# A change to a kernel

A Trainium2 kernel in raw Bass. Each change is traced through the code before it is run; then its result is given, and at the end why.

## The inputs

From the reference program:

~~~python
D_MODEL = 1024
BATCH = 1
SEQ = 256
DEPTH = 1
SB_WIDTH = D_MODEL // 2
SB_HEAD_DIM = 64
SB_HEADS = SB_WIDTH // SB_HEAD_DIM
SB_BLOCK = 128
HGRN_WIDTH = D_MODEL // 2
HGRN_HEAD_DIM = 128
HGRN_HEADS = HGRN_WIDTH // HGRN_HEAD_DIM
HGRN_CHUNK = 64
N_EXPERTS = 32
TOP_K = 4
D_FF = D_MODEL
SWIGLU_ALPHA = 1.702
SWIGLU_LIMIT = 7.0
EXPERT_BLOCK = 128
DEEPNORM_ALPHA = (2 * DEPTH) ** 0.25
DEEPNORM_BETA = (8 * DEPTH) ** -0.25
LN_EPS = 1e-5
RMS_EPS = 1e-6
IN_SPLITS = (SB_WIDTH, SB_WIDTH, SB_WIDTH, HGRN_WIDTH, HGRN_WIDTH, HGRN_WIDTH, HGRN_WIDTH, D_MODEL, D_MODEL)
IN_WIDTH = sum(IN_SPLITS)
GRID_W = 64
HEAD_DIM = 64
NA_HEADS = D_MODEL // 256
NA_WIDTH = NA_HEADS * HEAD_DIM
NA_KR_MAX = 8
NA_KC = 16
MLA_HEADS = D_MODEL // 128
MLA_NOPE = 64
MLA_ROPE = 32
MLA_V = 64
MLA_Q_RANK = 384
MLA_KV_RANK = 256
MLA_WIDTH = MLA_HEADS * MLA_V
ROPE_THETA = 10000.0
Q_BLOCK = 128
CONV_WIDTH = D_MODEL // 4
CONV_K = 3
D_MIX = NA_WIDTH + MLA_WIDTH + CONV_WIDTH
EPS = 1e-6
def setup_inputs(seed=0):
    out = dict(first_inputs(seed))
    for name, value in second_inputs(seed + 1).items():
        if name != "x":
            out[name + "_2"] = value
    return out
def setup_inputs(seed=0):
    import zlib
    import numpy as np
    out = dict(_drawn_inputs(seed))
    spreads = {}
    factors = {'hgrn_lb_logits': 8.0,
     'hgrn_norm_g': 6.514,
     'router_b': 6.779,
     'expert_b_up': 8.0,
     'expert_b_down': 8.0,
     'norm1_g_2': 3.602,
     'norm2_g_2': 3.8,
     'na_q_g_2': 8.0,
     'na_k_g_2': 8.0,
     'na_rpb_2': 8.0,
     'mla_q_a_g_2': 8.0,
     'mla_kv_a_g_2': 4.115,
     'mla_qn_g_2': 8.0,
     'mla_kn_g_2': 8.0,
     'mla_qr_g_2': 8.0,
     'mla_kr_g_2': 8.0,
     'conv_b_2': 64.0,
     'out_norm_g_2': 3.978}
    for name, (base, spread) in spreads.items():
        noise = np.random.default_rng([zlib.crc32(name.encode()), seed]).standard_normal(out[name].shape)
        drawn = base * np.exp(spread * noise) if base else spread * noise
        out[name] = __import__('jax').numpy.asarray(drawn.astype(out[name].dtype))
    for name, factor in factors.items():
        out[name] = (out[name] * factor).astype(out[name].dtype)
    return out
~~~

## The kernel

This version passes the check below. Parts that the changes do not touch are left out, as marked.

~~~python
from contextlib import ExitStack
import numpy as np
import concourse.bass as bass
from concourse import mybir
F32 = mybir.dt.float32
I32 = mybir.dt.int32
U32 = mybir.dt.uint32
R32 = mybir.dt.float32r
ALU = mybir.AluOpType
ACT = mybir.ActivationFunctionType
AX = mybir.AxisListType
P = 128
T = 256
TT = T // P
D = 1024
KD = D // P
CH = 256
# ... lines 18 to 26 left out
E = 32
# ... lines 28 to 32 left out
PER = 12
# ... lines 34 to 37 left out
PAIR = 2 * CHUNKS
# ... lines 39 to 42 left out
UP_CHUNKS = 4
NA = 4
# ... lines 45 to 67 left out
    def link(ins):
        c[1] += 1
        ins.then_inc(c[0], 1)
        eng.wait_ge(c[0], c[1])
# ... lines 72 to 74 left out
    def link(ins):
        c[0] += 1
        assert c[0] <= per
        ins.then_inc(sem, 1)
        eng.wait_ge(sem, base + c[0])
# ... lines 80 to 107 left out
SPLITS = [("in", i, half) for i in range(N_IN) for half in range(2)]
S_BRANCH = len(SPLITS)
SPLITS += [("branch", c, half) for c in (2, 3) for half in range(2)]
S_OUT = len(SPLITS)
# ... lines 112 to 151 left out
PROJ = (1, 2, 3, 4, 8, 9, 10, 11)
BLOCKS = (0, 2, 4, 6, 1, 3, 5, 7)
# ... lines 154 to 157 left out
L_OUT = 12
# ... lines 159 to 185 left out
def high_half(nc, k, act, n):
# ... lines 187 to 192 left out
    if n >= 4:
        act.wait_ge(k.half_used, n - 3)
# ... lines 195 to 206 left out
S_ALL = len(SPLITS)
PASSES = ((0, 0), (0, 1), (1, 0))
# ... lines 209 to 215 left out
        last = nc.tensor.matmul(k.ps[g:g + 32, 7, :].rearrange("p (s n) -> p s n", s=2),
                                k.cwin[:, q, 31 - pair:63 - pair], w[:, :, q, :], start=(pair == 0 and q < 4),
                                stop=(pair == N_ADA - 1 and q >= 4), skip_group_check=True)
# ... lines 219 to 222 left out
        last = nc.tensor.matmul(k.ps[:, 6, m * 32:(m + 1) * 32], k.ada_acc[:, m * P:(m + 1) * P], k.pick[:, :],
                                start=True, stop=True)
    last.then_inc(k.ada_summed, 1)
def load_last(k, sp, lo, hi):
    for i in range(lo, min(hi, N_LAST)):
        src, kt, n = k.last[i]
        if i >= len(LATE):
            sp.wait_ge(k.last_used, i - len(LATE) + 1)
# ... lines 231 to 247 left out
def transpose_tokens(nc, k, out, x, first, n, wait=None):
# ... lines 249 to 262 left out
def first_mix(nc, k, a):
    sem = k.sem
    rows_in, consts, x_in2 = sem("rows_in"), sem("consts"), sem("x_in_2")
    xT_done, x_high, x_low, half_used, evac = sem("xT_done"), k.x_high, k.x_low, k.half_used, k.evac
# ... lines 267 to 269 left out
    o_done, o_copied, on_ready, turned = (sem(n) for n in ("hg_out", "hg_copied", "hg_normed", "hg_turned"))
# ... lines 271 to 276 left out
    small = k.small
    ss, root, rs = small[:, 0:8], small[:, 8:16], small[:, 16:24]
# ... lines 279 to 283 left out
    with k.ctx_block("first_mix") as blk:
# ... lines 285 to 331 left out
        def _(pe):
# ... lines 333 to 349 left out
            def z(g):
# ... lines 351 to 354 left out
                for b in range(2):
# ... lines 356 to 358 left out
                    last = nc.tensor.matmul(k.ps[:, bank, T:T + P], key[:, P:T], q[:, P:T], start=False, stop=False,
                                            skip_group_check=True)
                last.then_inc(z_done, 1)
            def keep_sums(g):
                pe.wait_ge(lk_ready, g + 1)
                for b in range(2):
                    bank, lk = pair[g % 2][b], k.lk[g % 2]
                    nc.tensor.matmul(k.ps[:, bank, 0:T], k.tri[:, :], lk[:, b, 0:T], start=False, stop=False,
                                     skip_group_check=True)
                    nc.tensor.matmul(k.ps[:, bank, P:T], k.ones[:, :], lk[:, b, T:T + P], start=False, stop=False,
                                     skip_group_check=True)
                    last = nc.tensor.matmul(k.ps[:, bank, T:T + P], k.tri[:, :], lk[:, b, T:T + P], start=False, stop=True,
                                            skip_group_check=True)
# ... lines 372 to 394 left out
            def first_half(half):
                w = [v[:, half, :].rearrange("p (q c) -> p q c", c=CH) for v in (k.whi1, k.wlo1)]
                xs = (k.xhi, k.xlo)
# ... lines 398 to 407 left out
                last.then_inc(half_used, 1)
            def chunk_half(i, half):
# ... lines 410 to 413 left out
                xs = (k.xhi, k.xlo)
# ... lines 415 to 425 left out
                last.then_inc(half_used, 1)
# ... lines 427 to 434 left out
            for i in range(N_IN):
                for half in range(2):
# ... lines 437 to 466 left out
                    if at == (20, 1):
                        pe.wait_ge(on_ready, 1)
                        pe.wait_ge(o_evac, 3)
                        transpose_tokens(nc, k, k.flat[:, 1536:2560], k.on, 0, HEADS).then_inc(turned, 1)
# ... lines 471 to 473 left out
        def _(act):
            def evacuate(i):
                act.wait_ge(half_used, 2 * i + 2)
# ... lines 477 to 498 left out
            def decays(h):
                act.wait_ge(diff, h + 1)
                nc.scalar.activation(k.X[h % 2], k.X[h % 2], ACT.Exp).then_inc(expd, 1)
            def logs(g):
# ... lines 503 to 506 left out
                nc.scalar.activation(el, el, ACT.Ln, bias=1.0).then_inc(l_ready, 1)
# ... lines 508 to 531 left out
            for i in range(N_IN):
# ... lines 533 to 548 left out
                if i == 18:
                    act.wait_ge(sums, 1)
                    nc.scalar.activation(root, ss, ACT.Sqrt, bias=k.eps[:, 1:2], scale=1.0 / P).then_inc(roots, 1)
# ... lines 552 to 560 left out
        def _(dve):
# ... lines 562 to 707 left out
            dve.wait_ge(turned, 1)
# ... lines 709 to 733 left out
def fill(nc, k, bank, moving, n):
    for _ in range(n):
        nc.tensor.matmul(k.ps[:, bank, 0:moving.shape[-1]], k.ident[:, :], moving, start=True, stop=True)
def branches(nc, k, a):
    sem = k.sem
    merged, out_done, h_ready, hT_last = (sem(n) for n in ("merged", "out_tile", "h_ready", "hT_last"))
    var, root, hT_done, hT_ready = k.ln_var, k.ln_root, k.turned, k.hT_ready
# ... lines 741 to 744 left out
    gates, m, hT, xs = k.gates, k.xT, k.hT1, (k.xhi, k.xlo)
# ... lines 746 to 748 left out
    with k.ctx_block("branches") as blk:
        @blk.sync
        def _(sp):
# ... lines 752 to 755 left out
            sp.wait_ge(k.w_low1, S_OUT)
# ... lines 757 to 763 left out
            for c in (1, 2):
                sp.wait_ge(k.w_low1, S_OUT + 4 * c)
# ... lines 766 to 770 left out
        def _(pe):
# ... lines 772 to 796 left out
            for c in (2, 3):
                for half in range(2):
# ... lines 799 to 806 left out
                    last.then_inc(k.half_used, 1)
# ... lines 808 to 818 left out
            for n in range(S_OUT, S_OUT + 4):
                pe.wait_ge(k.x_low, X_M + SPLITS[n][2])
                out_half(n, range(TT)).then_inc(k.half_used, 1)
# ... lines 822 to 849 left out
        def _(act):
# ... lines 851 to 857 left out
            act.dma_start(k.g1, a["ln1_g"][0:1, :].to_broadcast([P, D])).then_inc(k.ln_in, 16)
            act.dma_start(k.b1, a["ln1_b"][0:1, :].to_broadcast([P, D])).then_inc(k.ln_in, 16)
            act_copy(nc, xs[0][:, 0:4, :], k.hgT).then_inc(k.x_high, 1)
            for n in range(S_BRANCH, S_OUT):
                high_half(nc, k, act, n)
            for n, row in enumerate((GATE1, GATE2)):
                for m in range(KD):
                    ins = nc.scalar.activation(k.diag[n][:, m * P:(m + 1) * P], k.ident[:, :], ACT.Copy,
                                               scale=k.mod[:, row + m:row + m + 1])
# ... lines 867 to 873 left out
            for t in range(TT):
                act.wait_ge(var, t + 1)
                nc.scalar.activation(k.root[:, t:t + 1], k.mv[:, t, 1:2], ACT.Sqrt, bias=k.eps[:, 0:1]).then_inc(root, 1)
# ... lines 877 to 879 left out
            for t in range(TT):
                act.wait_ge(negmax, t + 1)
                nc.scalar.activation(ex[:, t, :], lg[:, t, :], ACT.Exp, bias=k.small[:, t:t + 1]).then_inc(expd, 1)
# ... lines 883 to 920 left out
        def _(dve):
# ... lines 922 to 933 left out
            for c in range(2):
                f = k.flat[:, 2048 + c * 1024:2048 + (c + 1) * 1024].rearrange("p (m t) -> p m t", t=T)
                g = gates[:, 8 + 4 * c:12 + 4 * c, :]
                dve.wait_ge(k.half_used, S_BRANCH + 2 * c + 2)
# ... lines 938 to 953 left out
            def normed(t):
                nc.vector.bn_aggr(k.mv[:, t, :], k.stats[:, t, :, :]).then_inc(var, 1)
                dve.wait_ge(var, t + 1)
                dve.wait_ge(root, t + 1)
# ... lines 958 to 964 left out
            def top(t):
# ... lines 966 to 968 left out
                nc.vector.tensor_scalar(k.small[:, t:t + 1], m8[:, t, 0:1], -1.0, None, ALU.mult).then_inc(negmax, 1)
# ... lines 970 to 974 left out
            dve.wait_ge(k.half_used, S_OUT + 4)
# ... lines 976 to 991 left out
            nc.vector.tensor_tensor(k.gate[:, :, :], ex[:, :, :], bc(k.small[:, 4:6], 2, E), ALU.mult).then_inc(gate_ready, 1)
# ... lines 993 to 1030 left out
def experts(nc, k, a):
# ... lines 1032 to 1040 left out
    up, down, turned, rows, seT = k.ps[:, 0:2, :], k.ps[:, 2, :], k.ps[:, 3:5, :], k.ps[:, 5:7, :], k.ps[:, 7, 0:T]
# ... lines 1042 to 1047 left out
    with k.ctx_block("experts") as blk:
        @blk.sync
        def _(sp):
            sp.dma_start(k.b_dn[:, :], a["expert_b_down"][0]).then_inc(k.bias_in, 16)
            extra = extra_rounds(sp)
            def refill(first, done, lo, hi):
                for i in range(lo, hi):
                    sp.wait_ge(used, done + 2 * (i - PLACES + 1))
# ... lines 1056 to 1067 left out
            done = extra * (E * PER)
            sp.wait_ge(used, done + place_free(EXTRA))
# ... lines 1070 to 1073 left out
            for i, slot in enumerate(LATE):
                src, kt, cols = k.last[i]
                sp.wait_ge(used, done + slot_free(slot))
                sp.dma_start(slot_last(k, i, kt, cols), src).then_inc(k.last_in[i], 16)
        @blk.tensor
        def _(pe):
# ... lines 1080 to 1089 left out
            def up_weights(r, turn, at, n, h):
                for q in range(KD):
                    if q % 2 == 0:
                        chunk = expert_arrived(k, pe, r, turn, at * PAIR + h * UP_CHUNKS + q // 2)
                    w = chunk[:, (q % 2) * 2048:(q % 2 + 1) * 2048]
                    for u in range(2):
                        for a2 in range(2):
                            c = a2 * 1024 + u * 512
                            last = nc.tensor.matmul(up[a2 * CAP:(a2 + 1) * CAP, u, :], k.xg[:, q, h * CAP:(h + 1) * CAP],
                                                    w[:, c:c + 512], start=(q == 0), stop=(q == KD - 1),
                                                    skip_group_check=True)
# ... lines 1101 to 1108 left out
            def down_weights(r, turn, at, n, h, halves=(0, 1)):
# ... lines 1110 to 1112 left out
                for j in (2 * v + w for v in halves for w in range(2)):
                    if j % 2 == 0:
                        chunk = expert_arrived(k, pe, r, turn, at * PAIR + 2 * UP_CHUNKS + 2 * h + j // 2)
                    w = chunk[:, (j % 2) * 2048:(j % 2 + 1) * 2048]
                    for kk in range(2):
                        m = 2 * j + kk
                        for a2 in range(2):
                            c = kk * D + a2 * 512
                            last = nc.tensor.matmul(down[a2 * CAP:(a2 + 1) * CAP, :], k.act[:, h, m % 4, m // 4, :],
                                                    w[:, c:c + 512], start=(m == 0), stop=(m == KF - 1),
                                                    skip_group_check=True)
# ... lines 1124 to 1195 left out
        def _(dve):
# ... lines 1197 to 1204 left out
            nc.vector.tensor_copy(k.rounds[:, :], k.small[:, 12:13]).then_inc(k.rounds_ready, 1)
# ... lines 1206 to 1253 left out
def second_mix(nc, k, a):
    sem = k.sem
    x_ready, rms_ready, xn_ready = (sem(n) for n in ("x2_ready", "x2_rms", "xn_ready"))
# ... lines 1257 to 1266 left out
    x2, xn, hT, acc = k.h, k.xn, k.hT2, k.acc
# ... lines 1268 to 1272 left out
    xs, ws = (k.xhi2, k.xlo2), (k.whi2, k.wlo2)
    def half_done(eng, n):
        if n % 2:
            eng.wait_ge(k.last_used, PROJ[n // 2] + 1)
        else:
            eng.wait_ge(k.half_used, S_OUT + 4 + n // 2 + 1)
    with k.ctx_block("second_mix") as blk:
# ... lines 1280 to 1283 left out
        def _(pe):
            def projection(i):
# ... lines 1286 to 1291 left out
                last.then_inc(k.last_used, 1)
            def half_projection(i, half):
# ... lines 1294 to 1298 left out
                pe.wait_ge(k.w_low1, S_ALL + n + 1)
                w = [v[:, n % 3, 0:4 * cols].rearrange("p (q c) -> p q c", c=cols) for v in ws]
                for j in range(2):
                    for q in range(4):
                        for u, v in PASSES:
# ... lines 1304 to 1310 left out
                            last = nc.tensor.matmul(out, left, right, start=(j == kq == u == v == 0),
                                                    stop=(j == 1 and kq == KD - 1 and u == 1), skip_group_check=True)
                last.then_inc(k.last_used if half else k.half_used, 1)
# ... lines 1314 to 1327 left out
            fill(nc, k, 4, k.gB[:, 0, 0:512], 5)
            for t in range(TT):
                pe.wait_ge(xn_ready, t + 1)
                for m in range(KD):
                    last = nc.tensor.transpose(k.flat[:, 2048 + t * D + m * P:2048 + t * D + (m + 1) * P],
                                               xn[:, t, m * P:(m + 1) * P], k.ident[:, :])
                last.then_inc(xnT_done, 1)
            pe.wait_ge(bm_out, 2)
            fill(nc, k, 3, k.gB[:, 0, 0:512], 2)
# ... lines 1337 to 1345 left out
            for c in range(2):
# ... lines 1347 to 1351 left out
                last.then_inc(k.last_used, 1)
# ... lines 1353 to 1359 left out
            last.then_inc(k.last_used, 1)
# ... lines 1361 to 1414 left out
            for i in range(heads):
                if i + 2 < heads:
                    scores(i + 2)
                if i == heads - 1:
                    fill(nc, k, 7, k.gB[:, 0, 0:512], 1)
# ... lines 1420 to 1433 left out
            fill(nc, k, 0, k.gB[:, 0, 0:256], 1)
        @blk.scalar
        def _(act):
            link = chain(k, act, "act")
            def high(n):
                i, half = PROJ[n // 2], n % 2
# ... lines 1440 to 1446 left out
            link(nc.scalar.activation(k.root[:, :], k.eps[:, :], ACT.Sqrt))
            for t in range(TT):
                act.wait_ge(var_ready, t + 3)
                nc.scalar.activation(k.root[:, t:t + 1], k.mv[:, t, 1:2], ACT.Sqrt, bias=k.eps[:, 0:1])\
# ... lines 1451 to 1455 left out
            for t in range(TT):
                act.wait_ge(x_ready, t + 1)
                link(nc.scalar.activation(xn[:, t, :], x2[:, t, :], ACT.Square, accum_out=k.small[:, 2 + t:3 + t]))
                nc.scalar.activation(k.small[:, 4 + t:5 + t], k.small[:, 2 + t:3 + t], ACT.Sqrt, bias=k.eps[:, 1:2],
                                     scale=1.0 / D).then_inc(rms_ready, 1)
                high(t + 1)
            def square_roots(n, parts):
                act.wait_ge(sums, n + 1)
                for lo, hi, width in parts:
                    ins = nc.scalar.activation(k.sroot[:, lo:hi], ss[:, lo:hi], ACT.Sqrt, bias=k.eps[:, 1:2],
                                               scale=1.0 / width)
                ins.then_inc(roots, 1)
            for t in range(TT):
                act.wait_ge(xnT_done, t + 5)
                for m in range(4, KD):
                    at = 2048 + t * D + m * P
                    ins = nc.scalar.activation(hT[:, m, t * P:(t + 1) * P], k.flat[:, at:at + P], ACT.Identity,
                                               bias=k.mod[:, SHIFT1 + m:SHIFT1 + m + 1], scale=k.ada[:, m:m + 1])
                ins.then_inc(hT_ready, 1)
            def evacuate(i):
                act.wait_ge(k.last_used, i + 1)
# ... lines 1477 to 1486 left out
            for half in range(2):
                s = slice(4 * half, 4 * half + 4)
                act_copy(nc, xs[0][:, s, :], hT[:, s, :]).then_inc(k.x_high, 1)
# ... lines 1490 to 1503 left out
            for c in range(2):
                act.wait_ge(k.last_used, L_UQ + c + 1)
# ... lines 1506 to 1508 left out
            act.wait_ge(k.last_used, L_UKV + 1)
            for t in range(TT):
                act_copy(nc, kv[:, t, :], k.flat[:, 2048 + t * D:2048 + (t + 1) * D]).then_inc(q_evac, 1)
            high(10)
            square_roots(3, ((0, 16, 64), (16, 32, 32), (32, 48, 64)))
            def exps(i):
# ... lines 1515 to 1517 left out
                for t in range(TT):
                    src = k.sB[:, i % 2, t, :] if i < NA else k.ps[:, i % 3, t * T:(t + 1) * T]
                    ins = nc.scalar.activation(k.e[:, i % 2, t, :], src, ACT.Exp, bias=k.nmax[:, i, t:t + 1],
                                               scale=1.0 if i < NA else mscale, accum_out=k.den[:, i, t:t + 1])
# ... lines 1522 to 1535 left out
            nc.scalar.activation(k.k96T[0:96, :, :].rearrange("p h t -> p (h t)"), k.flat[0:96, 2048:4096], ACT.Copy,
                                 scale=k.cols[0:96, ROWS["k96"]:ROWS["k96"] + 1]).then_inc(kT_ready, 1)
# ... lines 1538 to 1541 left out
            nc.scalar.activation(k.q96T[0:96, :, :].rearrange("p h t -> p (h t)"), k.flat[0:96, 2048:4096], ACT.Copy,
                                 scale=k.cols[0:96, ROWS["q96"]:ROWS["q96"] + 1]).then_inc(qT_ready, 1)
# ... lines 1544 to 1554 left out
        def _(pool):
# ... lines 1556 to 1559 left out
            for half in range(2):
                v = k.bm[half * GW:(half + 1) * GW, :, :, :].rearrange("p t h (j w) -> p (t h j) w", w=GW)
                left, right = v[:, :, 0:GW - KC], v[:, :, KC:GW]
                link(nc.gpsimd.affine_select(out=left, in_=left, compare_op=ALU.is_ge, fill=BIG, base=KC // 2,
                                             pattern=[[0, TT * NA * 4], [1, GW - KC]], channel_multiplier=-1))
                ins = nc.gpsimd.affine_select(out=right, in_=right, compare_op=ALU.is_ge, fill=BIG,
# ... lines 1566 to 1588 left out
        def _(dve):
# ... lines 1590 to 1597 left out
            for t in range(TT):
                dve.wait_ge(root_ready, t + 3)
                link(nc.vector.reciprocal(k.rstd[:, t:t + 1], k.root[:, t:t + 1]))
# ... lines 1601 to 1605 left out
            for t in range(TT):
                dve.wait_ge(rms_ready, t + 1)
                link(nc.vector.reciprocal(k.small[:, t:t + 1], k.small[:, 4 + t:5 + t]))
                nc.vector.tensor_scalar(xn[:, t, :], x2[:, t, :], k.small[:, t:t + 1], None, ALU.mult).then_inc(xn_ready, 1)
            for t in range(TT):
                dve.wait_ge(xnT_done, t + 5)
                for m in range(4):
                    at = 2048 + t * D + m * P
# ... lines 1614 to 1621 left out
            def reciprocal(n, lo, hi):
                dve.wait_ge(roots, n + 1)
                link(nc.vector.reciprocal(rs[:, lo:hi], k.sroot[:, lo:hi]))
            def low(n):
                i, half = PROJ[n // 2], n % 2
                cols = k.last[i][2]
                at = slice(4 * half * cols, 4 * (half + 1) * cols)
                dve.wait_ge(k.w_high1, S_ALL + n + 1)
                nc.vector.tensor_tensor(ws[1][:, n % 3, 0:4 * cols], k.ring[:, LATE[i % len(LATE)], at],
                                        ws[0][:, n % 3, 0:4 * cols].bitcast(F32), ALU.subtract).then_inc(k.w_low1, 1)
            for half in range(2):
                s = slice(4 * half, 4 * half + 4)
                dve.wait_ge(k.x_high, X_H2 + half)
                nc.vector.tensor_tensor(xs[1][:, s, :], hT[:, s, :], xs[0][:, s, :].bitcast(F32), ALU.subtract)\
# ... lines 1636 to 1643 left out
            for lo, hi, at in parts:
                ins = nc.vector.tensor_reduce(ss[:, at:at + TT], sq[:, :, lo:hi], AX.X, ALU.add)
            ins.then_inc(sums, 1)
            low(7)
            reciprocal(1, 16, 22)
# ... lines 1649 to 1667 left out
            for t in range(TT):
                ins = nc.vector.tensor_reduce(ss[:, t * 8:(t + 1) * 8], sq[:, t, 0:512].rearrange("p (g n) -> p g n", n=64),
                                              AX.X, ALU.add)
            ins.then_inc(sums, 1)
            reciprocal(2, 0, 16)
# ... lines 1673 to 1680 left out
            for t in range(TT):
                v = sq[:, t, 0:768].rearrange("p (h n) -> p h n", n=96)
                nc.vector.tensor_reduce(ss[:, t * 8:(t + 1) * 8], v[:, :, 0:64], AX.X, ALU.add)
                ins = nc.vector.tensor_reduce(ss[:, 16 + t * 8:16 + (t + 1) * 8], v[:, :, 64:96], AX.X, ALU.add)
# ... lines 1685 to 1690 left out
            for t in range(TT):
                ins = nc.vector.tensor_reduce(ss[:, 32 + t * 8:32 + (t + 1) * 8],
                                              sq[:, t, 768:1280].rearrange("p (h n) -> p h n", n=64), AX.X, ALU.add)
# ... lines 1694 to 1696 left out
            reciprocal(3, 0, 48)
# ... lines 1698 to 1733 left out
            def maxima(i):
# ... lines 1735 to 1741 left out
                link(nc.vector.tensor_reduce(k.small[:, 0:TT], src, AX.X, ALU.max))
                nc.vector.tensor_scalar(k.nmax[:, i, :], k.small[:, 0:TT], -1.0 if i < NA else -mscale, None, ALU.mult)\
                    .then_inc(m_ready, 1)
            def out(i):
                dve.wait_ge(o_done, i + 1)
                link(nc.vector.reciprocal(k.rden[:, i, :], k.den[:, i, :]))
# ... lines 1748 to 1766 left out
def split_matmul(nc, out, stationary, moving, start, stop):
    for n, (i, j) in enumerate(PASSES):
        last = nc.tensor.matmul(out, stationary[i], moving[j], start=start and n == 0, stop=stop and n == 2)
    return last
def mix_sums(nc, k, link, lo, hi):
    v, sq = (x[:, :, :].rearrange("p t (g n) -> p t g n", n=64)[:, :, lo:hi] for x in (k.mixed, k.mixsq))
    link(nc.vector.tensor_tensor(sq, v, v, ALU.mult))
    for t in range(TT):
        last = nc.vector.tensor_reduce(k.ss[:, t * 16 + lo:t * 16 + hi], sq[:, t], AX.X, ALU.add)
    return last
def output(nc, k, a, y):
    sem = k.sem
    mn, mt, xs = (sem(n) for n in ("mix_normed", "mix_turned", "x3_added"))
    rroot, xn_ready, xt = sem("x3_rms"), sem("x3_normed"), sem("x3_turned")
    w_high, w_low, h_high, h_low, m_high, m_low = (sem(n) for n in (
        "w_high", "w_low", "h_high", "h_low", "mlp_high", "mlp_low"))
    half_high, half_low = sem("gu_half_high"), sem("gu_half_low")
    x3_sq, x3_sum, mlp_done = sem("x3_squares"), sem("x3_sum"), sem("mlp_done")
    g_sum = sem("gate_sum")
    sig, a_ready, stored, y_ready = sem("gate_sigmoid"), sem("mlp_ready"), sem("stored"), sem("y_out")
    x, xn, mixed, hT = k.h, k.xn, k.mixed, k.hraw
    g = mixed[:, :, :].rearrange("p t (g n) -> p (t g) n", n=64)
    with k.ctx_block("output") as blk:
        @blk.sync
        def _(sp):
            load_last(k, sp, L_OUT + len(LATE), N_LAST)
            for half in range(2):
                for t in range(TT):
                    sp.wait_ge(y_ready, half * 2 + t + 1)
                    sp.dma_start(y[0, t * P:(t + 1) * P, half * 512:(half + 1) * 512],
                                 xn[:, t, half * 512:(half + 1) * 512]).then_inc(stored, 16)
            sp.wait_ge(stored, 64)
        @blk.tensor
        def _(pe):
            def chunk(i):
                pe.wait_ge(w_high, i - L_OUT + 1)
# ... lines 1803 to 1810 stand in the diff
                                                  k.ident[:, :])
                        if t == TT - 1 and m % 2:
# ... lines 1813 to 1832 stand in the diff
                    if parted:
                        pe.wait_ge(half_low, 1)
                        w = [v[1][:, :].rearrange("p (k n) -> p k n", k=KD) for v in (k.whi, k.wlo)]
                    else:
                        w = chunk(L_GU + 2 * c + half)
                    if half == 0 and c >= 2:
                        pe.wait_ge(a_ready, c - 1)
                    for i, q in enumerate(range(KD) if parted else BLOCKS):
                        if parted and i == 4:
                            pe.wait_ge(w_low, L_GU + 1 - L_OUT + 1)
                        if c == half == 0:
                            pe.wait_ge(h_low, KD + i + 1)
                        for j in range(2):
                            out = k.ps[:, 4 * ((c + 1) % 2) + 2 * half + j, :]
                            s = slice(j * P, (j + 1) * P)
                            nc.tensor.matmul(out, w[0][:, q, s], k.hh[:, q, :, :].rearrange("p v t -> p (v t)"),
                                             start=(i == 0), stop=False, skip_group_check=True)
                            last = nc.tensor.matmul(out[:, 0:T], w[1][:, q, s], k.hhi[:, q, :], start=False,
                                                    stop=(i == KD - 1), skip_group_check=True)
                    last.then_inc(k.last_used, 1)
            pe.wait_ge(a_ready, F2 // CH - 1)
            for c in range(KF2 // 2):
                w = chunk(L_DOWN + c)
# ... lines 1856 to 1868 left out
                if not final:
                    last.then_inc(k.last_used, 1)
        @blk.scalar
        def _(act):
            def high_w(i):
                last_arrived(k, act, i)
                if i - L_OUT >= 2:
                    act.wait_ge(k.last_used, i - 1)
                act_copy(nc, k.whi[i % 2][:, :], k.ring[:, LATE[i % len(LATE)], :]).then_inc(w_high, 1)
            def high_part(i, part, done):
                s = slice(part * 1024, (part + 1) * 1024)
                last_arrived(k, act, i)
                act.wait_ge(k.last_used, i - 1)
                act_copy(nc, k.whi[i % 2][:, s], k.ring[:, LATE[i % len(LATE)], s]).then_inc(done, 1)
            def high_m(c):
                act.wait_ge(a_ready, c + 1)
                if c >= 2:
                    act.wait_ge(k.last_used, L_DOWN + c - 1)
                act_copy(nc, k.mhi[:, c % 2], k.mlp[:, 2 * c:2 * c + 2, :]).then_inc(m_high, 1)
            link = chain(k, act, "act")
            link(nc.scalar.activation(k.root[:, :], k.eps[:, :], ACT.Sqrt))
            act.wait_ge(k.sums, 5)
            nc.scalar.activation(k.sroot[:, 0:32], k.ss[:, 0:32], ACT.Sqrt, bias=k.eps[:, 1:2], scale=1.0 / 64)\
                .then_inc(k.roots, 1)
            high_w(L_OUT)
            high_w(L_OUT + 1)
            for i, m in enumerate(BLOCKS):
                act.wait_ge(mt, m // 2 + 1)
                if i >= 4:
# ... lines 1898 to 1915 stand in the diff
                if i >= 4:
                    act.wait_ge(h_low, KD + i - 3)
                own = i % 2 == 1
                ins = nc.scalar.activation((hT if own else k.hhi)[:, m, :], k.flat[:, m * T:(m + 1) * T], ACT.Identity,
                                           bias=k.mod[:, SHIFT2 + m:SHIFT2 + m + 1], scale=k.ada[:, KD + m:KD + m + 1])
                if own:
                    link(ins)
                    ins = act_copy(nc, k.hhi[:, m, :], hT[:, m, :])
                ins.then_inc(h_high, 1)
            high_part(L_GU + 1, 1, w_high)
            for c in range(F2 // CH):
                high_w(L_GU + 2 * c + 2)
                act.wait_ge(g_sum, c + 1)
                nc.scalar.activation(k.sB[:, c % 2, :, :].rearrange("p t n -> p (t n)"), k.gsum[:, c % 2, :],
                                     ACT.Sigmoid).then_inc(sig, 1)
                high_w(L_GU + 2 * c + 3)
                if c in (3, 4):
                    high_m(c - 3)
            for c in range(2, KF2 // 2):
                high_w(L_DOWN + c)
                high_m(c)
        @blk.vector
        def _(dve):
            link = chain(k, dve, "dve")
            def low_w(i):
                dve.wait_ge(w_high, i - L_OUT + 1)
                nc.vector.tensor_tensor(k.wlo[i % 2][:, :], k.ring[:, LATE[i % len(LATE)], :],
                                        k.whi[i % 2][:, :].bitcast(F32), ALU.subtract).then_inc(w_low, 1)
            def low_part(i, part, high, count, done):
                s = slice(part * 1024, (part + 1) * 1024)
                dve.wait_ge(high, count)
                nc.vector.tensor_tensor(k.wlo[i % 2][:, s], k.ring[:, LATE[i % len(LATE)], s],
                                        k.whi[i % 2][:, s].bitcast(F32), ALU.subtract).then_inc(done, 1)
            def low_m(c):
                dve.wait_ge(m_high, c + 1)
                nc.vector.tensor_tensor(k.mlo[:, c % 2], k.mlp[:, 2 * c:2 * c + 2, :], k.mhi[:, c % 2].bitcast(F32),
                                        ALU.subtract).then_inc(m_low, 1)
            mix_sums(nc, k, link, 8, 12).then_inc(k.sums, 1)
            dve.wait_ge(k.roots, 5)
            link(nc.vector.reciprocal(k.srs[:, 0:32], k.sroot[:, 0:32]))
            for t in range(TT):
                v = g[:, t * 16:(t + 1) * 16, :]
                nc.vector.tensor_tensor(v, v, bc(k.srs[:, t * 16:(t + 1) * 16], 2, 64), ALU.mult).then_inc(mn, 1)
            low_w(L_OUT)
            for i, m in enumerate(BLOCKS):
                dve.wait_ge(h_high, i + 1)
                nc.vector.scalar_tensor_tensor(out=k.hlo[:, m, :], in0=k.flat[:, m * T:(m + 1) * T],
                                               scalar=k.cols[:, ROWS["onorm"] + m:ROWS["onorm"] + m + 1],
# ... lines 1964 to 1983 stand in the diff
                dve.wait_ge(h_high, KD + i + 1)
                if i % 2 == 0:
                    link(nc.vector.tensor_scalar(hT[:, m, :], k.flat[:, m * T:(m + 1) * T], k.ada[:, KD + m:KD + m + 1],
                                                 k.mod[:, SHIFT2 + m:SHIFT2 + m + 1], ALU.mult, ALU.add))
                nc.vector.tensor_tensor(k.hlo[:, m, :], hT[:, m, :], k.hhi[:, m, :].bitcast(F32), ALU.subtract)\
                    .then_inc(h_low, 1)
            low_part(L_GU + 1, 1, w_high, L_GU + 1 - L_OUT + 1, w_low)
            def added(out, c, half):
                v = k.ps[:, 4 * ((c + 1) % 2) + 2 * half:4 * ((c + 1) % 2) + 2 * half + 2, :]
                return nc.vector.tensor_reduce(out.rearrange("p (j t) -> p j t", j=2),
                                               v.rearrange("p j (v t) -> p j t v", v=2), AX.X, ALU.add)
            for c in range(F2 // CH):
                low_w(L_GU + 2 * c + 2)
                dve.wait_ge(k.last_used, L_GU + 2 * c + 1)
                added(k.gsum[:, c % 2, :], c, 0).then_inc(g_sum, 1)
                low_w(L_GU + 2 * c + 3)
                s = k.sB[:, c % 2, :, :].rearrange("p t n -> p (t n)")
                dve.wait_ge(sig, c + 1)
                link(nc.vector.tensor_tensor(s, s, k.gsum[:, c % 2, :], ALU.mult))
                dve.wait_ge(k.last_used, L_GU + 2 * c + 2)
# ... lines 2004 to 2008 left out
            for c in range(2, KF2 // 2):
                low_w(L_DOWN + c)
                low_m(c)
            for half in range(2):
                s = slice(half * 512, (half + 1) * 512)
                for t in range(TT):
                    dve.wait_ge(mlp_done, 2 * half + t + 1)
                    link(nc.vector.tensor_tensor(xn[:, t, s], k.ps[:, 2 * half + t, :], k.gB[:, 1, s], ALU.mult))
                    nc.vector.tensor_tensor(xn[:, t, s], xn[:, t, s], x[:, t, s], ALU.add).then_inc(y_ready, 1)
def program(nc, a, y):
    with ExitStack() as whole:
        k = Kit()
        k.sem = lambda name: whole.enter_context(nc.semaphore(name))
# ... lines 2022 to 2024 left out
        k.ps = whole.enter_context(nc.psum_tensor("ps", [P, 8, 512], F32))
# ... lines 2026 to 2031 left out
        k.eps = sb("eps", [P, 2])
# ... lines 2033 to 2035 left out
        k.small = sb("small", [P, 64])
        k.h = sb("h", [P, TT, D])
        k.wide = sb("x_xT_xn", [P, 3 * TT * D])
        k.x, k.xn = (k.wide[:, n * TT * D:(n + 1) * TT * D].rearrange("p (t n) -> p t n", t=TT) for n in (0, 2))
        k.xT = k.wide[:, TT * D:2 * TT * D].rearrange("p (k t) -> p k t", t=T)
        k.gB = k.x
# ... lines 2042 to 2047 left out
        k.root, k.rstd = sb("root", [P, TT]), sb("rstd", [P, TT])
# ... lines 2049 to 2056 left out
        k.w_high1, k.half_used, k.x_high, k.x_low = (k.sem(n) for n in ("w_high1", "half_used", "x_high", "x_low"))
# ... lines 2058 to 2061 left out
        k.last_used = k.sem("last_used")
# ... lines 2063 to 2068 left out
        k.evac, k.ln_var, k.ln_root, k.turned, k.hT_ready, k.sums, k.roots = (k.sem(n) for n in (
# ... lines 2070 to 2072 left out
        k.first, k.last = first_chunks(a), last_chunks(a)
# ... lines 2074 to 2078 left out
        with ExitStack() as early:
            k.tmp = lambda name, shape, dt=F32: early.enter_context(nc.sbuf_tensor(name, shape, dt))
            k.sbv, k.hgv = (k.xn[:, n, :].rearrange("p (t n) -> p t n", t=TT) for n in range(2))
# ... lines 2082 to 2087 left out
            k.X = [v.rearrange("p a b -> p (a b)").rearrange("p (l t) -> p l t", t=T) for v in (k.xT[:, :, :], k.x[:, :, :])]
# ... lines 2089 to 2109 left out
            k.ada_acc, k.cwin, k.pick = k.tmp("ada_acc", [P, 2 * CH]), k.tmp("cwin", [P, KD, 63]), k.tmp("pick", [P, E])
# ... lines 2111 to 2136 left out
            k.bm_raw = k.xn[:, :, :].rearrange("p t n -> p (t n)")[:, 0:NA * BM_W].rearrange("p (h n) -> p h n", h=NA)
# ... lines 2138 to 2151 left out
        with ExitStack() as late:
# ... lines 2153 to 2158 left out
            k.acc = ht("acc", [P, TT, D])
            k.g2, k.b2 = (k.xT[:, 4 * n:4 * n + 4, :].rearrange("p k t -> p (k t)") for n in range(2))
            k.late_loads = [(k.g2[:, :], a["ln2_g"][0:1, :].to_broadcast([P, D])),
                            (k.b2[:, :], a["ln2_b"][0:1, :].to_broadcast([P, D]))]
            with ExitStack() as middle:
# ... lines 2164 to 2166 left out
                k.xg, k.y = md("xg", [P, KD, 2 * CAP]), md("y", [P, D])
                k.hrow = md("hrow", [P, D])
# ... lines 2169 to 2190 left out
            k.kv, k.mixed, k.q96T = k.acc, k.xn, view(1024, 2048, NM)
            k.ckT, k.qm, k.k96 = view(0, 1280, 5), view(1280, 1536, TT), view(2816, 1536, TT)
            k.sB, k.pt, k.e = (view(n, 1024).rearrange("p (b t n) -> p b t n", b=2, t=TT) for n in (0, 3072, 7168))
            k.mixsq = view(4096, 2 * D, TT)
# ... lines 2195 to 2198 left out
            k.whi, k.wlo = ([lt(f"{n}{b}", [P, SLOT], R32) for b in range(2)] for n in ("w_hi", "w_lo"))
            k.hh = lt("h_halves", [P, KD, 2, T], R32)
            k.hhi, k.hlo = k.hh[:, :, 0, :], k.hh[:, :, 1, :]
# ... lines 2202 to 2204 left out
def kernel(**inputs):
# ... lines 2206 to 2213 left out
    y = nc.dram_tensor("out_y", (1, T, D), F32, kind="ExternalOutput").ap()
    program(nc, aps, y)
    return run_bass_kernel_spmd(nc, [arrays], core_ids=[0]).results[0]["out_y"]
~~~

## The check

Each version is built for the chip and then run in the instruction-level simulator with its race detector on. The run must end, and the outputs must be finite and agree with the reference within bounds. A version can fail by a data race, a semaphore race, a deadlock, NaN or inf, wrong values, a read of memory that it has not written, or a refusal by the build. The simulator fills memory that was never written with NaN and refuses most reads of bytes that still belong to an earlier tile.

## Change 1, to the kernel above

~~~diff
--- before.py
+++ after.py
@@ -1803,8 +1803,10 @@
                 pe.wait_ge(w_low, i - L_OUT + 1)
                 _, kt, n = k.last[i]
                 return [v[:, 0:kt * n].rearrange("p (k n) -> p k n", k=kt) for v in (k.whi[i % 2], k.wlo[i % 2])]
-            def turned(x, ready, done):
+            def turned(x, ready, done, fills=0):
                 for t in range(TT):
+                    if t:
+                        fill(nc, k, 4, k.gB[:, 0, 0:512], fills)
                     pe.wait_ge(ready, t + 1)
                     for m in range(KD):
                         ins = nc.tensor.transpose(k.flat[:, m * T + t * P:m * T + (t + 1) * P], x[:, t, m * P:(m + 1) * P],
@@ -1813,20 +1815,36 @@
                             ins.then_inc(done, 1)
             fill(nc, k, 4, k.gB[:, 0, 0:512], 3)
             turned(mixed, mn, mt)
-            for c in range(4):
+            def out_product(c, w, t, q, u, v, first):
+                return nc.tensor.matmul(k.ps[:, 4 + c, t * CH:(t + 1) * CH], (k.hhi, k.hlo)[u][:, q, t * P:(t + 1) * P],
+                                        w[v][:, q, :], start=first, stop=False, skip_group_check=True)
+            w = [v[:, :].rearrange("p (k n) -> p k n", k=KD) for v in (k.whi[L_OUT % 2], k.wlo[L_OUT % 2])]
+            pe.wait_ge(w_high, 1)
+            for u, v in ((0, 0), (0, 1), (1, 0)):
+                if v:
+                    pe.wait_ge(w_low, 1)
+                for i, q in enumerate(BLOCKS):
+                    if (u, v) == (0, 0):
+                        pe.wait_ge(h_high, i + 1)
+                    if u:
+                        pe.wait_ge(h_low, i + 1)
+                    for t in range(TT):
+                        last = out_product(0, w, t, q, u, v, i == t == u == v == 0)
+            last.then_inc(k.last_used, 1)
+            for c in (1, 2):
                 w = chunk(L_OUT + c)
                 for i, q in enumerate(BLOCKS):
-                    if c == 0:
-                        pe.wait_ge(h_low, i + 1)
                     for t in range(TT):
                         for u, v in PASSES:
-                            last = nc.tensor.matmul(k.ps[:, 4 + c, t * CH:(t + 1) * CH],
-                                                    (k.hhi, k.hlo)[u][:, q, t * P:(t + 1) * P], w[v][:, q, :],
-                                                    start=(i == t == u == v == 0), stop=(i == KD - 1 and t == 1 and u == 1),
-                                                    skip_group_check=True)
+                            last = out_product(c, w, t, q, u, v, i == t == u == v == 0)
                 last.then_inc(k.last_used, 1)
-            fill(nc, k, 0, k.gB[:, 0, 0:512], 4)
-            turned(xn, xn_ready, xt)
+            w = chunk(L_OUT + 3)
+            for t in range(TT):
+                for i, q in enumerate(BLOCKS):
+                    for u, v in PASSES:
+                        last = out_product(3, w, t, q, u, v, i == t == u == v == 0)
+                last.then_inc(k.half_used if t == 0 else k.last_used, 1)
+            turned(xn, xn_ready, xt, 2)
             for c in range(F2 // CH):
                 for half in range(2):
                     parted = c == 0 and half == 1
@@ -1898,18 +1916,21 @@
                     act.wait_ge(h_low, 0 + i - 3)
                 nc.scalar.activation(k.hhi[:, m, :], k.flat[:, m * T:(m + 1) * T], ACT.Copy,
                                      scale=k.cols[:, ROWS["onorm"] + m:ROWS["onorm"] + m + 1]).then_inc(h_high, 1)
-            for c in range(4):
+            def squared(c, t):
+                s = slice(c * CH, (c + 1) * CH)
+                return nc.scalar.activation(xn[:, t, s], x[:, t, s], ACT.Square,
+                                            accum_out=k.small[:, 8 + 4 * t + c:9 + 4 * t + c])
+            for c in range(3):
                 act.wait_ge(xs, c + 1)
-                s = slice(c * CH, (c + 1) * CH)
                 for t in range(TT):
-                    ins = nc.scalar.activation(xn[:, t, s], x[:, t, s], ACT.Square,
-                                               accum_out=k.small[:, 8 + 2 * c + t:9 + 2 * c + t])
-                if c < 3:
-                    high_w(L_OUT + 2 + c)
-            ins.then_inc(x3_sq, 1)
-            act.wait_ge(x3_sum, 1)
-            nc.scalar.activation(k.root[:, :], k.small[:, 2:4], ACT.Sqrt, bias=k.eps[:, 1:2], scale=1.0 / D)\
-                .then_inc(rroot, 1)
+                    squared(c, t)
+                high_w(L_OUT + 2 + c)
+            for t in range(TT):
+                act.wait_ge(xs, t + 4)
+                squared(3, t).then_inc(x3_sq, 1)
+                act.wait_ge(x3_sum, t + 1)
+                nc.scalar.activation(k.root[:, t:t + 1], k.small[:, 2 + t:3 + t], ACT.Sqrt, bias=k.eps[:, 1:2], scale=1.0 / D)\
+                    .then_inc(rroot, 1)
             high_part(L_GU + 1, 0, half_high)
             for i, m in enumerate(BLOCKS):
                 act.wait_ge(xt, m // 2 + 1)
@@ -1964,20 +1985,26 @@
                                                in1=k.hhi[:, m, :].bitcast(F32), op0=ALU.mult, op1=ALU.subtract)\
                     .then_inc(h_low, 1)
             low_w(L_OUT + 1)
-            for c in range(4):
+            for c in range(3):
                 dve.wait_ge(k.last_used, L_OUT + c + 1)
                 s = slice(c * CH, (c + 1) * CH)
                 link(nc.vector.tensor_tensor(xn[:, :, s], k.ps[:, 4 + c, :].rearrange("p (t n) -> p t n", t=TT),
                                              bc(k.gB[:, 0, s], 1, TT), ALU.mult))
                 nc.vector.tensor_tensor(x[:, :, s], x[:, :, s], xn[:, :, s], ALU.add).then_inc(xs, 1)
-                if c < 3:
-                    low_w(L_OUT + 2 + c)
-            dve.wait_ge(x3_sq, 1)
-            nc.vector.tensor_reduce(k.small[:, 2:4], k.small[:, 8:16].rearrange("p (c t) -> p t c", t=TT), AX.X, ALU.add)\
-                .then_inc(x3_sum, 1)
-            dve.wait_ge(rroot, 1)
-            link(nc.vector.reciprocal(k.small[:, 0:2], k.root[:, :]))
-            for t in range(TT):
+                low_w(L_OUT + 2 + c)
+            s = slice(3 * CH, 4 * CH)
+            for t in range(TT):
+                if t == 0:
+                    dve.wait_ge(k.half_used, S_ALL + len(PROJ) + 1)
+                else:
+                    dve.wait_ge(k.last_used, L_OUT + 4)
+                link(nc.vector.tensor_tensor(xn[:, t, s], k.ps[:, 7, t * CH:(t + 1) * CH], k.gB[:, 0, s], ALU.mult))
+                nc.vector.tensor_tensor(x[:, t, s], x[:, t, s], xn[:, t, s], ALU.add).then_inc(xs, 1)
+                dve.wait_ge(x3_sq, t + 1)
+                nc.vector.tensor_reduce(k.small[:, 2 + t:3 + t], k.small[:, 8 + 4 * t:12 + 4 * t], AX.X, ALU.add)\
+                    .then_inc(x3_sum, 1)
+                dve.wait_ge(rroot, t + 1)
+                link(nc.vector.reciprocal(k.small[:, t:t + 1], k.root[:, t:t + 1]))
                 nc.vector.tensor_scalar(xn[:, t, :], x[:, t, :], k.small[:, t:t + 1], None, ALU.mult).then_inc(xn_ready, 1)
             low_part(L_GU + 1, 0, half_high, 1, half_low)
             for i, m in enumerate(BLOCKS):
~~~

### Trace

1. Hunks in order.
- PE `turned` gains `fills`: between t=0 and t=1 it writes bank 4 from `k.gB`.
- PE out product: c=0 is pass-major and waits on `w_high`, `w_low`, `h_high`, `h_low`. c=1,2 go through `chunk`. c=3 is token-major in bank 7, with `half_used` after t=0 and `last_used` after t=1. The `fill` of bank 0 goes, and `turned(xn, xn_ready, xt, 2)` follows.
- ACT: `squared(c, t)` writes `xn` and `small[8+4t+c]`. The last chunk runs per t with `xs`, `x3_sq`, `x3_sum`, `rroot`.
- DVE: chunks 0..2 as before. Chunk 3 runs per t, reading bank 7 by halves, then the sum, reciprocal and `xn` scaling per t.

2. Does `fills` overwrite live data? The first call uses 0, so `range(0)` issues nothing. The second writes bank 4 after the t=0 transposes, which sit behind `pe.wait_ge(ready, t + 1)` with `xn_ready` at 1. DVE raises that after its linked read of `k.ps[:, 4 + c, :]` for c=0, so bank 4 is dead by then. The next use, half 0 of c=0 in gate/up, opens banks 4 and 5 with `start=(i == 0)`.

3. Operands of product c=0. Pass (0,0) at i=0 reads `k.hhi` block 0 after `h_high` 1, and `whi[0]` after `w_high` 1. `L_OUT` is 12, so index 12 % 2 = 0 matches `high_w(L_OUT)`. Pass (0,1) reads `wlo[0]` behind `w_low` 1. Pass (1,0) reads `hlo` behind `h_low` i+1, up to 8 at i=7. Each operand's writer is waited for.

4. Accumulation bits in c=0: start is true only at i=t=u=v=0. That clears bank 4's bits, left by the opening fill. The t=1 columns 256:512 then see clear bits and overwrite at i=0. Bank 7 behaves the same in c=3: the start comes at t=0, i=0, and all t=1 matmuls are without start onto columns whose bits are still clear. `stop=False` throughout is harmless on the chip, because the Trainium skill's PSUM page says last_mm has no observable effect. Values come out right.

5. Counts of `last_used`. Product 0 ends at L_OUT+1, product 1 at +2, product 2 at +3, and product 3's t=1 at +4. `high_w(L_OUT+2)` waits `i - 1` = L_OUT+1 before reusing buffer 0, and `high_w(L_OUT+4)` waits L_OUT+3. DVE waits L_OUT+1..+3, then L_OUT+4 at t=1. `half_done` in the second mix shows `half_used` reaching S_OUT+4+8. Four output splits make S_ALL equal S_OUT+4, since `for n in range(S_OUT, S_OUT + 4)` indexes `SPLITS`. The new increment makes S_ALL+8+1, the value waited for.

6. Could the engines deadlock? PE needs `h_low` 8, which DVE produces after `low_w(L_OUT)`. `low_w(L_OUT+1)` then feeds `chunk(13)`. ACT's `high_w(L_OUT+2)` needs `xs` 1, which DVE raises on `last_used` 13. For c=3, PE needs `w_low` 4, from `low_w(L_OUT+3)` after the c=1 evacuation. The tail alternates `xs` 4, `x3_sq` 1, `x3_sum` 1, `rroot` 1, `xn_ready` 1, then the same for t=1. No cycle.

7. Statistics columns: t=0 uses small 8..11 and t=1 uses 12..15. The reduction reads `8+4t:12+4t`, exactly the four written. ACT's strict FIFO puts the earlier `squared` before the one that increments `x3_sq`. Sums go to 2 and 3, reciprocals to 0 and 1. All bytes are written before being read.

8. `xn` reuse: DVE scales `xn[:, 0, :]` after `rroot` 1, which follows all t=0 squares on ACT. Its t=1 product writes `xn[:, 1, s]`, while PE transposes t=0 only. Disjoint. The transposes write banks 0..3, whose ACT and DVE readers finished before PE passed `h_low` 8.

9. Who touches bank 7 while DVE evacuates t=0? PE increments `k.half_used` on its last t=0 matmul, then immediately issues 24 t=1 matmuls to `k.ps[:, 7, 256:512]`. No wait stands between the two t trips, as `chunk(L_OUT + 3)` was called before the loop. DVE waits `half_used` S_ALL+9 and reads `k.ps[:, 7, 0:256]`. The columns are disjoint, so no value overlaps. All 128 partitions and the same 2 KiB bank are shared, however.

10. Does anything order that read against the t=1 writes? DVE waits `last_used` L_OUT+4 only at t=1, after this read. Earlier DVE waits cover product 2 at most, and PE waits on no DVE signal until `xn_ready` 1, after its t=1 matmuls. So the pair is unordered both ways. The Trainium skill on PSUM says a TensorE write and a VectorE read on one bank and quadrant collide even at disjoint columns, and that the hardware neither arbitrates nor stalls.

11. Could timing hide it? Before the read DVE has `low_w(L_OUT+4)`, which needs ACT's `high_w(L_OUT+4)` after `xs` 3; the two 2048-wide passes may delay it by microseconds while PE runs on. On some schedules the read may fall after t=1 ends. That is timing, not an edge, and a detector working from ordering still sees it. The surrounding code respects banks: `act.wait_ge(h_low, 0 + i - 3)` holds ACT's read of block 1 until DVE's read of block 0 in the same bank is done, with no shared bytes otherwise at risk. Before the change DVE read bank 7 only after L_OUT+4.

12. Remaining access: DVE's t=1 read of bank 7 follows L_OUT+4, and the next bank-7 write, half 1 of gate/up, lies behind `xn_ready` 2. Clean.

13. Counts, weights, statistics and accumulation close. One fault remains: PE writing bank 7 columns 256:512 unordered with DVE reading columns 0:256. A PSUM bank conflict is forecast, with residual doubt over whether disjoint columns or lucky timing escape detection.

Verdict before the run: it fails with a data race (chance of passing: 10 in 100).

### Result

The version deadlocked.

~~~text
DeadlockException: Deadlock detected!
simulate(): machine quiescent with 58 timeline(s) still parked — deadlock:
  core 0 I-6299: parked on SemWait { wait: SyncWait { sync_type: semaphore, id: 121, ant_name: Some("last_used"), wait_mode: sem_ge_imm, wait_value: Some(17), wait_reg: None }, receive_overhead_ns: 0 }
  core 0 I-6603: parked on SemWait { wait: SyncWait { sync_type: semaphore, id: 238, ant_name: Some("x3_normed"), wait_mode: sem_ge_imm, wait_value: Some(1), wait_reg: None }, receive_overhead_ns: 29 }
~~~

## Trying a fix

The `last_used` 17 wait is likely SP's next refill; `x3_normed` 1 is PE's second `turned`. Only two of 58 parked timelines show. DVE never raised `xn_ready`: the added wait `S_ALL + len(PROJ) + 1` on `half_used` is unreachable. Step 5 took `S_ALL` as `S_OUT + 4`, but `branches` waits for `w_low1` at `S_OUT + 4 * c` up to `S_OUT + 8`, so `S_ALL` is likely `S_OUT + 8`. `half_done` starts `half_used` at `S_OUT + 4`; eight projections and the new increment give `S_OUT + 13`, four short of 17. The wait needs `half_done`'s base. Behind it lies step 10's conflict in bank 7; moving t=0 to bank 5, drained before `w_low` 4, keeps the early evacuation, and t=1 then needs its own start.

~~~diff
--- before.py
+++ after.py
@@ -1843,5 +1843,5 @@
                 for i, q in enumerate(BLOCKS):
                     for u, v in PASSES:
-                        last = out_product(3, w, t, q, u, v, i == t == u == v == 0)
+                        last = out_product(1 + 2 * t, w, t, q, u, v, i == u == v == 0)
                 last.then_inc(k.half_used if t == 0 else k.last_used, 1)
             turned(xn, xn_ready, xt, 2)
@@ -1996,8 +1996,8 @@
             for t in range(TT):
                 if t == 0:
-                    dve.wait_ge(k.half_used, S_ALL + len(PROJ) + 1)
+                    dve.wait_ge(k.half_used, S_OUT + 4 + len(PROJ) + 1)
                 else:
                     dve.wait_ge(k.last_used, L_OUT + 4)
-                link(nc.vector.tensor_tensor(xn[:, t, s], k.ps[:, 7, t * CH:(t + 1) * CH], k.gB[:, 0, s], ALU.mult))
+                link(nc.vector.tensor_tensor(xn[:, t, s], k.ps[:, 5 + 2 * t, t * CH:(t + 1) * CH], k.gB[:, 0, s], ALU.mult))
                 nc.vector.tensor_tensor(x[:, t, s], x[:, t, s], xn[:, t, s], ALU.add).then_inc(xs, 1)
                 dve.wait_ge(x3_sq, t + 1)
~~~

The t=0 wait now equals the count its own product reaches, so the chain to `xn_ready` 1 can run. Bank 5 holds t=0 while PE fills bank 7 with t=1; gate/up reopens bank 5 only after `xn_ready` 2. Each half starts its own bank. The remaining risk is an unseen `half_used` increment in a left-out line, or a fault in the tail that never ran. A pass is likely. Chance of passing: 86 in 100.

The patched version passed the check.

The run confirms that `half_used` reaches `S_OUT + 13`, and the patch cures the deadlock; the patched version was not run on a chip. The bank 5 lines were never tested alone, so no run shows that the check needs them. The early t=0 evacuation stays; only the shared bank of chunk 3 is given up. Holding t=1's matmuls for `xs` 4 would also separate the accesses, but loses the overlap. That `S_ALL` is exactly `S_OUT + 8`, which puts the old wait at `S_OUT + 17` and four short, was a guess at left-out lines.

## Why change 1 failed

A wait for at least a count must stay within what its own semaphore's increments supply; the rule is the code's own counting. Before the change, this evacuation waited only on `last_used`, at `L_OUT + c + 1`, which product c reaches itself. A chip would hang as well: the Trainium skill's page on debugging hangs lists unsatisfiable semaphore waits as a cause. That is not run.

The trace in hindsight. Step 5 went wrong: "Four output splits make S_ALL equal S_OUT+4, since `for n in range(S_OUT, S_OUT + 4)` indexes `SPLITS`". That loop shows only which splits it handles itself; it does not bound the list. `half_done` was read correctly, yet its base was exchanged for `S_ALL`.

Step 6 ("The tail alternates `xs` 4") and step 13 ("Counts ... close") inherit the error; the stall is no cycle, only a count nobody reaches.

Steps 9 and 10 name a second fault, a hazard by the bank rule that step 10 states, but DVE parks before that read, so no run shows it. The patched version does not have it: t=0 goes to bank 5 and t=1 to bank 7. Before the change, `dve.wait_ge(k.last_used, L_OUT + c + 1)` put the bank 7 read after both halves.

To carry over. When a change adds a wait on a semaphore that has run through earlier blocks, add up its increments, and prove that a constant borrowed from another semaphore's numbering equals that sum before using it.
